# A change to a kernel

A Trainium2 kernel in Tile. Each change is traced through the code before it is run; then its result is given, and at the end why.

## The inputs

From the reference program:

~~~python
D_MODEL = 1024
BATCH = 1
SEQ = 256
DEPTH = 2
N_Q_HEADS = 8
N_KV_HEADS = 2
HEAD_DIM = 128
Q_GROUP = N_Q_HEADS // N_KV_HEADS
ATTN_WIDTH = N_Q_HEADS * HEAD_DIM
KV_WIDTH = N_KV_HEADS * HEAD_DIM
ROPE_AXIS_DIM = HEAD_DIM // 2
ROPE_THETA = 10000.0
GRID_W = 64
Q_BLOCK = 128
LRU_WIDTH = D_MODEL
LRU_BLOCKS = 8
LRU_BLOCK_W = LRU_WIDTH // LRU_BLOCKS
CONV_WIDTH = 4
CONV_PAD_LEFT = 2
CONV_PAD_RIGHT = 1
LRU_C = 8.0
N_BRANCHES = 2
IN_WIDTH = ATTN_WIDTH + 2 * KV_WIDTH + 2 * LRU_WIDTH + N_BRANCHES * D_MODEL
D_FF = 2816
N_EXPERTS = 8
TOP_K = 2
EXPERT_FF = 3584
N_DENSE = (DEPTH + 1) // 2
N_MOE = DEPTH // 2
N_MOD = 6
NORM_EPS = 1e-6
kernel_name = "hybrid_rglru_gqa_axialrope_moe_encoder"
~~~

The reference program's inputs, by name, type and shape:

~~~text
x: float32 [1, 256, 1024]
c: float32 [1, 1024]
w_mod: float32 [2, 1024, 6144]
b_mod: float32 [2, 6144]
w_in: float32 [2, 1024, 5632]
q_norm_gain: float32 [2, 128]
k_norm_gain: float32 [2, 128]
conv_w: float32 [2, 4, 1024]
conv_b: float32 [2, 1024]
lru_w_a: float32 [2, 2, 8, 128, 128]
lru_b_a: float32 [2, 2, 1024]
lru_w_x: float32 [2, 2, 8, 128, 128]
lru_b_x: float32 [2, 2, 1024]
lru_lambda: float32 [2, 2, 1024]
w_o_attn: float32 [2, 1024, 1024]
w_o_lru: float32 [2, 1024, 1024]
w_out: float32 [2, 1024, 1024]
ffn_w_gate: float32 [1, 1024, 2816]
ffn_w_up: float32 [1, 1024, 2816]
ffn_w_down: float32 [1, 2816, 1024]
router_w: float32 [1, 1024, 8]
router_b: float32 [1, 8]
moe_w_gate: float32 [1, 8, 1024, 3584]
moe_w_up: float32 [1, 8, 1024, 3584]
moe_w_down: float32 [1, 8, 3584, 1024]
final_gain: float32 [1024]
~~~

## The kernel

This version passes the check below. Parts that the changes do not touch are left out, as marked.

~~~python
import contextlib
import numpy as np
import concourse.bass as bass
import concourse.tile as tile
from concourse import mybir
from concourse.bass import ds
F32 = mybir.dt.float32
F32R = mybir.dt.float32r
I32 = mybir.dt.int32
U32 = mybir.dt.uint32
AF = mybir.ActivationFunctionType
OP = mybir.AluOpType
AX = mybir.AxisListType
T = 256
D = 1024
ND = D // 128
IN_W = 5632
D_FF = 2816
NE = 8
E_FF = 3584
EPS = 1e-6
GRID_W = 64
_CW, _CB, _BA, _BX, _LAM, _BM = 0, 32, 40, 56, 72, 88
_LV = 136
_VC = 2 * _LV
_VR = _VC + 8
NV = _VR + 64
_ID, _IOTA = 0, 128
NC_ = 256
def trunk(tc, a, out, dbg=None):
    nc = tc.nc
    ctx = contextlib.ExitStack()
    cst = ctx.enter_context(tc.tile_pool(name="cst", bufs=1))
    wts = ctx.enter_context(tc.tile_pool(name="wts", bufs=1))
    act = ctx.enter_context(tc.tile_pool(name="act", bufs=1))
    psp = ctx.enter_context(tc.tile_pool(name="psp", bufs=1, space=bass.MemoryType.PSUM))
    ctx.enter_context(tc.manual_schedule())
    V, S, PE, G = nc.vector, nc.scalar, nc.tensor, nc.gpsimd
    def place3(dt):
        return wts.tile([128, 2048], dt, name="raw3", tag="raw3", bufs=1)
    raws = [place3(F32) if i == 3 else wts.tile([128, 2048], F32, name=f"raw{i}") for i in range(7)]
    wls = [wts.tile([128, 2048], F32R, name=f"wl{i}") for i in range(2)]
    SLOTS = {"rawa": raws[:3], "lru": raws[4:6], "mod": raws[5:], "mod1": raws[6:], "first": raws[1:],
             "wh": [wts.tile([128, 2048], F32R, name=f"wh{i}") for i in range(3)],
             "wl": wls}
    turn = {n: 0 for n in [*SLOTS, "wla", "raw"]}
    def slot(n):
        turn[n] += 1
        return SLOTS[n][(turn[n] - 1) % len(SLOTS[n])]
    BUFS = {"big": 7, "big2": 1, "t4k": 4, "t2k": 5, "t1k": 3, "cs": 2, "rsq": 2, "smq": 2}
    def buf(tag, shape, dt=F32, name=None):
        return act.tile(list(shape), dt, name=name or tag, tag=tag, bufs=BUFS.get(tag, 1))
    def big(name, dt=F32, shape=(128, ND, T)):
        return buf("big", shape, dt, name)
    def pm(name, shape):
        return psp.tile(shape, F32, name=name, tag="m", bufs=4)
    def pd(name, shape):
        return psp.tile(shape, F32, name=name, tag="d", bufs=4)
    def axpy(m, r, w):
        V.scalar_tensor_tensor(out=m, in0=r, scalar=w, in1=m, op0=OP.mult, op1=OP.add)
    def load(src, tag, q=None):
        r = slot(tag)
        (q or nc.sync).dma_start(out=r, in_=src)
        return r
    def split_act(hi, lo, src):
        S.copy(hi, src)
        V.tensor_tensor(out=lo, in0=src, in1=hi.bitcast(F32), op=OP.subtract)
# ... lines 68 to 71 left out
        def __init__(self, src, mm_hi, mm_lo, post=None):
            self.src, self.mm_hi, self.mm_lo, self.post = src, mm_hi, mm_lo, post
    class Run:
        def __init__(self, units, raw, wl, nxt=(), carry=((), {}, {}), engs=(V,)):
            self.units, self.tag, self.wl, self.nxt, self.engs = units, raw, wl, nxt, engs
            self.la = len(SLOTS[wl]) - 1
            self.ahead = self.la + 1 + len(SLOTS[raw])
            self.pe_at, self.ev_at = {}, {}
            self.raw, self.hi, self.lo = list(carry[0]), dict(carry[1]), dict(carry[2])
            self.i = 0
        def total(self):
            return len(self.units) + len(self.nxt)
        def carry(self):
            n = len(self.units)
            return (self.raw[n:],) + tuple({j - n: v for j, v in d.items() if j >= n} for d in (self.hi, self.lo))
        def at(self, u, pe=None, ev=None):
            if pe:
                self.pe_at.setdefault(u, []).append(pe)
            if ev:
                self.ev_at.setdefault(u, []).append(ev)
        def defer(self, pe=None, ev=None, d=1):
            self.at(self.i + d, pe, ev)
        def loads(self, upto):
            while len(self.raw) < min(upto, self.total()):
                j, n = len(self.raw), len(self.units)
                self.raw.append(load(self.units[j].src if j < n else self.nxt[j - n], self.tag))
        def make_hi(self, j):
            if j < self.total() and j not in self.hi:
                self.hi[j] = slot("wh")
                S.copy(self.hi[j], self.raw[j])
        def make_lo(self, j):
            if j < self.total() and j not in self.lo:
                self.lo[j] = slot(self.wl)
                self.engs[j % len(self.engs)].tensor_tensor(out=self.lo[j], in0=self.raw[j], in1=self.hi[j].bitcast(F32), op=OP.subtract)
        def start(self):
            self.loads(len(SLOTS[self.tag]))
            for j in range(self.la + 1):
                self.make_hi(j)
            for j in range(self.la):
                self.make_lo(j)
        def go(self, upto=None):
            upto = len(self.units) if upto is None else upto
            while self.i < upto:
                i = self.i
# ... lines 116 to 118 left out
                if u.pre:
                    u.pre()
                self.make_hi(i + self.la)
                if self.la < 2:
                    self.make_hi(i + self.la + 1)
                self.make_lo(i + self.la)
                self.loads(i + self.ahead)
                u.mm_hi(self.hi[i])
                if not u.keep:
                    self.make_hi(i + self.la + 1)
                for f in self.pe_at.pop(i, []):
                    f()
                u.mm_lo(self.lo[i])
                if not u.mm_last:
                    self.make_hi(i + self.la + 1)
                for f in self.ev_at.pop(i, []):
                    f()
# ... lines 136 to 138 left out
    vec = cst.tile([128, NV], F32, name="vec")
    nc.sync.dma_start(out=vec, in_=a["vecs"])
    xT = cst.tile([128, ND, T], F32, name="xT")
    con = cst.tile([128, NC_], F32, name="con")
    ones = cst.tile([128, 128], F32, name="ones")
    V.memset(ones, 1.0)
    eps = cst.tile([128, 1], F32, name="eps")
# ... lines 146 to 148 left out
    cact = cst.tile([128, 8], F32, name="cact")
    modc = [cst.tile([128, 48], F32, name=f"modc{l}") for l in range(2)]
    g2row = cst.tile([128, D], F32, name="g2row")
    class Mod:
        def __init__(self, l, i, row=False, bank=pd):
            self.l, self.i, self.row, self.bank = l, i, row, bank
            self.r = [None, None]
        def load1(self, hv, q=None, tag="mod"):
            self.r[hv] = load(a["w_mod"][self.l, self.i, hv], tag, q)
        def acc(self, k):
            r = self.r[k // 4][:, (k % 4) * 512:(k % 4 + 1) * 512]
            if k == 0:
                self.m = buf("macc", [128, 512])
                G.tensor_tensor(out=self.m, in0=r, in1=cact[:, 0:1].to_broadcast([128, 512]), op=OP.mult)
            elif k < 4:
                G.tensor_tensor(out=r, in0=r, in1=cact[:, k:k + 1].to_broadcast([128, 512]), op=OP.mult)
                G.tensor_tensor(out=self.m, in0=self.m, in1=r, op=OP.add)
            else:
                axpy(self.m, r, cact[:, k:k + 1])
        def half0(self):
            r = [self.r[0][:, k * 512:(k + 1) * 512] for k in range(4)]
            self.m = buf("t4k", [128, 512], name="macc1")
            V.tensor_scalar(self.m, r[0], cact[:, 0:1], None, op0=OP.mult)
            axpy(self.m, r[1], cact[:, 1:2])
            for k in (2, 3):
                S.activation(r[k], r[k], AF.Identity, scale=cact[:, k:k + 1])
            G.tensor_tensor(out=r[2], in0=r[2], in1=r[3], op=OP.add)
        def half1(self):
            V.tensor_tensor(out=self.m, in0=self.m, in1=self.r[0][:, 1024:1536], op=OP.add)
            r = [self.r[1][:, k * 512:(k + 1) * 512] for k in range(4)]
            S.activation(r[3], r[3], AF.Identity, scale=cact[:, 7:8])
            for k in range(3):
                axpy(self.m, r[k], cact[:, 4 + k:5 + k])
            V.tensor_tensor(out=self.m, in0=self.m, in1=r[3], op=OP.add)
        def sums(self):
            if self.row:
                self.p = self.bank("modrow", [128, 512])
                PE.matmul(self.p, ones, self.m, start=True, stop=True)
                return
            self.p = self.bank("modp", [128, 4])
            for j in range(4):
                PE.matmul(self.p[:, j:j + 1], self.m[:, j * 128:(j + 1) * 128], ones[:, 0:1], start=True, stop=True)
        def done(self):
            l, i, p = self.l, self.i, self.p
            if self.row:
                h = (i - 10) * 512
                V.tensor_tensor(out=g2row[:, h:h + 512], in0=p, in1=g2row[:, h:h + 512], op=OP.add)
                return
            c = modc[l][:, 4 * i:4 * i + 4]
            b = vec[:, l * _LV + _BM + 4 * i:l * _LV + _BM + 4 * i + 4]
            part = i // 2
            V.scalar_tensor_tensor(out=c, in0=p, scalar=1.0 if part in (1, 4) else 0.0, in1=b, op0=OP.add, op1=OP.add)
            if part == 2:
                V.tensor_scalar(c, c, 0.5, None, op0=OP.mult)
    def mod_task(run, u0, m, n, tag="mod", late=0):
        run.at(u0 - 1, ev=lambda: m.load1(0, G, tag))
        run.at(u0 - 1 + (n // 2 if tag == "mod1" else 0), ev=lambda: m.load1(1, G, tag))
        for k in range(8):
            run.at(u0 if k < 4 else u0 + n - 1, ev=lambda k=k: m.acc(k))
        run.at(u0 + n + late, pe=m.sums, ev=m.done)
    def modcol(l, part, f):
        return modc[l][:, part * 8 + f:part * 8 + f + 1]
    def rsqrt(y, x, scale, eng=V, tag="rq"):
        n = x.shape[1]
        m = buf(tag + "m", [128, 8])[:, 0:n]
        u = buf(tag + "u", [128, 8])[:, 0:n]
        V.tensor_scalar(m, x, scale, EPS, op0=OP.mult, op1=OP.add)
        yi = y.bitcast(I32)
        V.tensor_scalar(yi, m.bitcast(I32), 1, None, op0=OP.logical_shift_right)
        V.tensor_scalar(yi, yi, -1.0, float(0x5f3759df), op0=OP.mult, op1=OP.add)
        for _ in range(3):
            eng.tensor_tensor(out=u, in0=y, in1=y, op=OP.mult)
            if eng is V:
                V.scalar_tensor_tensor(out=u, in0=u, scalar=-0.5, in1=m, op0=OP.mult, op1=OP.mult)
                V.scalar_tensor_tensor(out=y, in0=u, scalar=1.5, in1=y, op0=OP.add, op1=OP.mult)
            else:
                eng.tensor_tensor(out=u, in0=u, in1=m, op=OP.mult)
                eng.tensor_scalar(u, u, -0.5, 1.5, op0=OP.mult, op1=OP.add)
                eng.tensor_tensor(out=y, in0=y, in1=u, op=OP.mult)
    class Norm:
        def __init__(self, bank=pd, rw=None):
            self.p, self.bank, self.rw = None, bank, rw
        def square(self, f):
            sq = buf("t1k", [128, T], name="sq")
            S.activation(sq, xT[:, f, :], AF.Square)
            return sq
        def sums(self, f, sq, n=ND):
            if self.p is None:
                self.p = self.bank("ssq", [128, 9, 2])
            kw = dict(stop=(f == n - 1), skip_group_check=True)
            for t in range(2):
                PE.matmul(self.p[:, 8, t:t + 1], sq[:, t * 128:(t + 1) * 128], ones[:, 0:1],
                          start=(f == 0 and t == 0), **kw)
                if self.rw:
                    PE.matmul(self.p[:, 0:8, t], xT[:, f, t * 128:(t + 1) * 128], self.rw()[:, f, :], start=False, **kw)
        def table(self):
            d = buf("sqt", [128, 1])
            S.activation(d, eps, AF.Sqrt)
        def root(self):
            p = self.p[:, 8, :]
            self.rs = y = buf("rs", [128, 2])
            m, u = buf("rqm", [128, 2]), buf("rqu", [128, 2])
            S.activation(y, p, AF.Sqrt, scale=1.0 / D, bias=eps)
            V.tensor_scalar(m, p, 1.0 / D, EPS, op0=OP.mult, op1=OP.add)
            V.reciprocal(y, y)
            V.tensor_tensor(out=u, in0=y, in1=y, op=OP.mult)
            V.scalar_tensor_tensor(out=u, in0=u, scalar=-0.5, in1=m, op0=OP.mult, op1=OP.mult)
            V.scalar_tensor_tensor(out=y, in0=u, scalar=1.5, in1=y, op0=OP.add, op1=OP.mult)
        def scale(self, bank):
            self.root()
            dg = buf("t1k", [128, 2, 128], name="dg")
            V.tensor_tensor(out=dg, in0=ident[:, None, :].to_broadcast([128, 2, 128]),
                            in1=self.rs[:, :, None].to_broadcast([128, 2, 128]), op=OP.mult)
            self.rb = bank("rb", [128, T])
            PE.matmul(self.rb, ones, dg.rearrange("p t n -> p (t n)"), start=True, stop=True)
        def split(self, l, sh, sc):
            self.hh, self.hl = big("hh", F32R), big("hl", F32R)
            self.part(l, sh, sc, range(ND))()
            return self.hh, self.hl
        def part(self, l, sh, sc, fs, late=4):
            prev = []
            def low():
                f, h = prev.pop(0)
                V.scalar_tensor_tensor(out=self.hl[:, f, :], in0=h, scalar=modcol(l, sh, f),
                                       in1=self.hh[:, f, :].bitcast(F32), op0=OP.add, op1=OP.subtract)
            def lows():
                while prev:
                    low()
            for f in fs:
                h = buf("t2k", [128, T], name="h")
                V.scalar_tensor_tensor(out=h, in0=xT[:, f, :], scalar=modcol(l, sc, f), in1=self.rb,
                                       op0=OP.mult, op1=OP.mult)
                S.activation(self.hh[:, f, :], h, AF.Identity, bias=modcol(l, sh, f))
                prev.append((f, h))
                if len(prev) == late:
                    low()
            return lows
    def unit_T(src, x, use, last=False, new=False):
        st = {}
        kw = dict(skip_group_check=True)
        def part(fs, w, parts, first):
            w = w.rearrange("p (k f) -> p k f", k=ND)
            for k in range(ND):
                for f in fs:
                    for v, xv in enumerate(parts):
                        PE.matmul(st["p"][f][:, 0, :], w[:, k, f * 128:(f + 1) * 128], xv[:, k, :],
                                  start=(f == fs[0] and k == 0 and v == 0 and first), stop=(not first and k == ND - 1), **kw)
        def mm_hi(w):
            st["w"] = w
            if last:
                st["p"] = [pm("gt", [128, 1, T]), pm("gt", [128, 1, T])]
            else:
                p = pm("gt", [128, 2, T])
                st["p"] = [p[:, 0:1, :], p[:, 1:2, :]]
                st["all"] = p
            xh, xl = x()
            part((0,) if last else (0, 1), w, (xh,) if new else (xh, xl), True)
        def mm_lo(w):
            xh, xl = x()
            if last:
                part((0,), w, (xh,), False)
                use(st["p"][0], 0)
                part((1,), st["w"], (xh, xl), True)
                part((1,), w, (xh,), False)
                use(st["p"][1], 1)
                return
            part((0, 1), w, (xh,), False)
            if new:
                part((0, 1), st["w"], (xl,), False)
        un = Unit(src, mm_hi, mm_lo, None if last else lambda: use(st["all"]))
        un.keep, un.mm_last = last or new, last
        return un
    def units_tok(src, x, use):
        st = {}
        def half(hv):
            def go(w, parts, first, last):
                for kk in range(4):
                    for t in range(2):
                        for v, xv in enumerate(parts):
                            PE.matmul(st["p"][t], xv[:, 4 * hv + kk, t * 128:(t + 1) * 128], w[:, kk * 512:(kk + 1) * 512],
                                      start=(first and kk == 0 and v == 0), stop=(last and kk == 3))
            def mm_hi(w):
                if hv == 0:
                    st["p"] = [pm("gk", [128, 512]) for _ in range(2)]
                go(w, x(), hv == 0, False)
            def mm_lo(w):
                go(w, x()[:1], False, hv == 1)
            return Unit(src[hv], mm_hi, mm_lo, (lambda: use(st["p"])) if hv else None)
        return [half(0), half(1)]
    MIX = 34
    def mixer(l, nrm, run, U):
        vb = l * _LV
        M = {}
        w_T, w_tok = a["w_in_T"][l], a["w_in_tok"][l]
        units = run.units
        def h():
            return M["hh"], M["hl"]
        def tiny():
            lam = vec[:, vb + _LAM:vb + _LAM + 16]
            sp = buf("rt", [128, 6, 16], name="sp")
            ab, z, s2, q, k4, nk4 = (sp[:, j, :] for j in range(6))
            V.scalar_tensor_tensor(out=ab, in0=lam, scalar=-1.0, in1=lam, op0=OP.mult, op1=OP.max)
            S.activation(z, ab, AF.Exp, scale=-1.0)
            V.tensor_scalar(s2, z, 2.0, None, op0=OP.add)
            V.reciprocal(s2, s2)
            V.tensor_tensor(out=s2, in0=s2, in1=z, op=OP.mult)
            V.tensor_tensor(out=z, in0=s2, in1=s2, op=OP.mult)
            V.tensor_scalar(q, z, 1.0 / 17, 1.0 / 15, op0=OP.mult, op1=OP.add)
            for j in (13, 11, 9, 7, 5, 3, 1):
                V.tensor_tensor(out=q, in0=q, in1=z, op=OP.mult)
                V.tensor_scalar(q, q, 1.0 / j, None, op0=OP.add)
            V.scalar_tensor_tensor(out=q, in0=q, scalar=2.0, in1=s2, op0=OP.mult, op1=OP.mult)
            V.tensor_scalar(s2, lam, -1.0, 0.0, op0=OP.mult, op1=OP.max)
            V.tensor_tensor(out=q, in0=q, in1=s2, op=OP.add)
            V.tensor_scalar(nk4, q, -4.0, None, op0=OP.mult)
            V.tensor_scalar(q, q, 2.0, None, op0=OP.mult)
            bh = buf("bh", [128, 32])
            V.tensor_scalar(bh, vec[:, vb + _BA:vb + _BA + 32], 0.5, None, op0=OP.mult)
            M["nk4"], M["k2"], M["bh"] = nk4, q, bh
        def tables():
            cs = buf("t2k", [128, 2, 256], name="cs")
            gn = buf("t1k", [128, 2, 128], name="gn")
            nc.sync.dma_start(out=cs, in_=a["cossin"])
# ... lines 372 to 399 left out
        def lru(hf, u_load, u_gate, u_scan):
            n0 = 4 * hf
            K = {}
            def fetch():
                K["w"] = load(a["lru_w"][l, hf], "lru").rearrange("p (g e n j) -> p g e n j", g=2, e=2, n=4)
            def gate_pe(e, j):
                def go():
                    p = K["p", e, j] = pd("gate", [128, 2, T])
                    for g in range(2):
                        PE.matmul(p[:, g, :], K["w"][:, g, e, j, :], M["xc"][:, n0 + j, :], start=True, stop=True)
                return go
# ... lines 411 to 428 left out
            def root():
                for e in range(2):
                    tr, ti, la = K[e]
                    S.activation(tr, tr, AF.Sqrt)
                    V.scalar_tensor_tensor(out=tr, in0=la, scalar=1.0, in1=tr, op0=OP.add, op1=OP.mult)
            def scan(e):
                def go():
# ... lines 436 to 439 left out
                    V.scalar_tensor_tensor(out=ti, in0=tr, scalar=0.5, in1=ti, op0=OP.mult, op1=OP.mult)
                    edge = 0 if e == 0 else T - 1
                    V.memset(la[:, :, edge:edge + 1], 0.0)
                    af, uf = la.rearrange("p n t -> p (n t)"), ti.rearrange("p n t -> p (n t)")
                    if e == 0:
                        V.tensor_tensor_scan(out=hs.rearrange("p n t -> p (n t)"), data0=af, data1=uf,
                                             initial=0.0, op0=OP.mult, op1=OP.add)
                    else:
                        V.tensor_tensor_scan(out=tr.rearrange("p n t -> p (n t)")[:, ::-1], data0=af[:, ::-1],
                                             data1=uf[:, ::-1], initial=0.0, op0=OP.mult, op1=OP.add)
# ... lines 450 to 458 left out
        def rope(p, n, g, t, ss):
            sq = buf("t2k", [128, n, 128], name="qsq")
            o = buf("t2k", [128, n, 128], name="qr")
            u = buf("t2k", [128, n, 128], name="qu")
            ts = slice(t * 128, (t + 1) * 128)
            tab = M["tab"]
            p3 = p.rearrange("p (n i) -> p n i", n=n)
            S.activation(sq, p3, AF.Square)
            p5 = p.rearrange("p (n x s i) -> p n x s i", n=n, x=2, s=2)
            u5 = u.rearrange("p n (x s i) -> p n x s i", x=2, s=2)
# ... lines 469 to 473 left out
            G.tensor_tensor(out=o, in0=o, in1=u, op=OP.add)
            V.tensor_reduce(out=ss, in_=sq, axis=AX.X, op=OP.add)
            return o
        def use_kv(p):
# ... lines 478 to 482 left out
            for t in range(2):
                os.append(rope(p[t][:, 0:256], 2, 1, t, sm[:, 2 * t:2 * t + 2]))
                S.copy(M["vt"][:, t, :], p[t][:, 256:512])
            rk = buf("rsk", [128, 4])
# ... lines 487 to 489 left out
            def pe():
                M["kp"] = pd("kTp", [128, 2, T])
                for t in range(2):
                    for g in range(2):
                        PE.transpose(M["kp"][:, g, t * 128:(t + 1) * 128], os[t][:, g, :], ident)
            run.defer(pe, lambda: S.copy(M["kT"], M["kp"]), d=2)
        def use_q(c):
            def use(p):
                if c == 0:
                    M["qT"] = big("qT")
                sq = buf("smq", [128, 2, 4])
                def one(t):
                    o = rope(p[t], 4, 0, t, sq[:, t, :])
                    P = {}
                    def pe():
                        P["p"] = pd("qTp", [128, 4, 128])
                        for j in range(4):
                            PE.transpose(P["p"][:, j, :], o[:, j, :], ident)
                    def ev():
                        S.copy(M["qT"][:, 4 * c:4 * c + 4, t * 128:(t + 1) * 128], P["p"])
                        if t == 1:
                            r = M["rq", c] = buf("rsq", [128, 8])
                            rsqrt(r, sq.rearrange("p t h -> p (t h)"), 1.0 / 128, G, "rp")
                            G.tensor_scalar(r, r, 128.0 ** -0.5, None, op0=OP.mult)
                    run.defer(pe, ev, d=2)
# ... lines 515 to 517 left out
        def heads(h0, u):
            g, c = h0 // 4, h0 // 4
            H = {}
            hs = (0, 1)
            def scores():
                for n in hs:
                    H["s", n] = pd("score", [128, 2, T])
                    for t in range(2):
                        PE.matmul(H["s", n][:, t, :], M["qT"][:, h0 + n, t * 128:(t + 1) * 128], M["kT"][:, g, :],
                                  start=True, stop=True)
            def softmax():
                sc = buf("sc", [128, 3, 2, 2])
                rq = M["rq", c].rearrange("p (t h) -> p t h", t=2)[:, :, h0 % 4:h0 % 4 + 2]
                for n in hs:
                    V.tensor_reduce(out=sc[:, 0, :, n], in_=H["s", n], axis=AX.X, op=OP.max)
                V.scalar_tensor_tensor(out=sc[:, 1], in0=sc[:, 0], scalar=-1.0, in1=rq, op0=OP.mult, op1=OP.mult)
                for n in hs:
                    pr = H["p", n] = buf("t2k", [128, 2, T], name="pr")
                    for t in range(2):
                        S.activation(pr[:, t, :], H["s", n][:, t, :], AF.Exp, scale=rq[:, t, n:n + 1],
                                     bias=sc[:, 1, t, n:n + 1], accum_out=sc[:, 2, t, n:n + 1])
                V.reciprocal(sc[:, 2], sc[:, 2])
                for t in range(2):
                    V.tensor_scalar(H["p", 0][:, t, :], H["p", 0][:, t, :], sc[:, 2, t, 0:1], None, op0=OP.mult)
                p = H["p", 1]
                G.tensor_tensor(out=p, in0=p, in1=sc[:, 2, :, 1:2].to_broadcast([128, 2, T]), op=OP.mult)
            def turn_pe():
                for n in hs:
                    H["t", n] = pm("prT", [128, 2, T])
                    for t in range(2):
                        for k in range(2):
                            PE.transpose(H["t", n][:, k, t * 128:(t + 1) * 128],
                                         H["p", n][:, t, k * 128:(k + 1) * 128], ident)
            def turn_ev():
                for n in hs:
                    H["pT", n] = buf("t2k", [128, 2, T], name="pT")
                    S.copy(H["pT", n], H["t", n])
            def values_pe():
                H["y"] = pd("yat", [128, 2, T])
                for n in hs:
                    for k in range(2):
                        PE.matmul(H["y"][:, n, :], M["vt"][:, k, g * 128:(g + 1) * 128], H["pT", n][:, k, :],
                                  start=(k == 0), stop=(k == 1))
            def values_ev():
                if h0 == 0:
                    M["ah"], M["al"] = big("ah", F32R), buf("big2", [128, ND, T], F32R, "al")
                split_act(M["ah"][:, h0:h0 + 2, :], M["al"][:, h0:h0 + 2, :], H["y"])
# ... lines 565 to 567 left out
        def use_gate(n, b):
            def use(p):
                if b == 0:
                    M[n] = big(n)
                S.activation(M[n][:, 2 * b:2 * b + 2, :], p, AF.Tanh, scale=0.5)
            return use
        def use_xg(b):
            def use(p):
                if b == 0:
                    M["yh"], M["yl"] = big("yh", F32R), big("yl", F32R)
                fs = slice(2 * b, 2 * b + 2)
                ge = buf("t2k", [128, 2, T], name="ge")
                S.activation(ge, p, AF.Gelu_apprx_tanh)
                V.tensor_tensor(out=ge, in0=ge, in1=M["hs"][:, fs, :], op=OP.mult)
                split_act(M["yh"][:, fs, :], M["yl"][:, fs, :], ge)
            return use
        def use_olru(b):
            def use(p):
                g = M["gl"][:, 2 * b:2 * b + 2, :]
                V.scalar_tensor_tensor(out=g, in0=g, scalar=1.0, in1=p, op0=OP.add, op1=OP.mult)
            return use
        def use_oattn(b):
            def use(p):
                if b == 0:
                    M["mh"], M["ml"] = big("mh", F32R), big("ml", F32R)
                fs = slice(2 * b, 2 * b + 2)
                g = M["ga"][:, fs, :]
                V.scalar_tensor_tensor(out=g, in0=g, scalar=1.0, in1=p, op0=OP.add, op1=OP.mult)
                V.tensor_tensor(out=g, in0=g, in1=M["gl"][:, fs, :], op=OP.add)
                split_act(M["mh"][:, fs, :], M["ml"][:, fs, :], g)
            return use
        n2 = Norm(rw=(lambda: R["rw"]) if l else None)
        def use_out(b):
            sq = [None, None]
            def one(p, j):
                f = 2 * b + j
                V.scalar_tensor_tensor(out=xT[:, f, :], in0=p, scalar=modcol(l, 2, f),
                                       in1=xT[:, f, :], op0=OP.mult, op1=OP.add)
                sq[j] = n2.square(f)
            def pe():
                for j in range(2):
                    n2.sums(2 * b + j, sq[j])
            def use(p):
                one(p[:, 0, :], 0)
                one(p[:, 1, :], 1)
                run.defer(pe, d=0)
            def use_last(p, j):
                one(p[:, 0, :], j)
                if j:
                    pe()
            return use if b < 3 else use_last
        first = len(units)
        units += [unit_T(w_T[b], h, use_xr(b), new=(b == 0)) for b in range(4)]
# ... lines 621 to 630 left out
        def pre():
            if l:
                nrm.scale(pd)
                nrm.split(1, 0, 1)
            M["hh"], M["hl"] = nrm.hh, nrm.hl
        units[U].pre = pre
        run.at(U + 31, ev=n2.table)
        if l:
            run.at(U - 20, ev=tiny)
        else:
            n2.tiny = tiny
        run.at(U + 6, ev=tables)
# ... lines 643 to 652 left out
    FFN = 33
    def ffn(nrm, run, U):
        M = {}
        NB = D_FF // 256
        units = run.units
        n1 = Norm(pm)
        def h():
            return M["hh"], M["hl"]
        def use_gate(b):
            def use(p):
                M["g", b] = p
            return use
        def use_up(b):
            def use(p):
                sg = buf("t2k", [128, 2, T], name="sg")
                Ah, Al = (buf("t2k", [128, 2, T], F32R, "A" + v) for v in "hl")
                S.activation(sg, M["g", b], AF.Silu)
                V.tensor_tensor(out=sg, in0=sg, in1=p, op=OP.mult)
                split_act(Ah, Al, sg)
                M["A", b] = Ah, Al
            return use
        def unit_down(b):
            st = {}
            last = b == NB - 1
            def go(v, w, i, dt):
                PE.matmul(M["dac"][dt // 2][:, dt % 2, :], w[:, i * D + dt * 128:i * D + (dt + 1) * 128],
                          M["A", b][v][:, i, :], start=(v == 0 and not st.get("lo") and b == 0 and i == 0 and dt % 2 == 0),
                          stop=(last and i == 1 and bool(st.get("lo"))), skip_group_check=True)
            def mm_hi(w):
                if b == 0:
                    M["dac"] = [pd("dacc", [128, 2, T]) for _ in range(4)]
                st["w"] = w
                if not last:
                    for v in range(2):
                        for i in range(2):
                            for dt in range(ND):
                                go(v, w, i, dt)
            def mm_lo(w):
                if last:
                    for dt in range(ND):
# ... lines 693 to 699 left out
                        if dt % 2:
                            out(dt - 1)
                            out(dt)
                    for f, sq in st["sq"]:
                        n1.sums(f, sq)
                    return
                st["lo"] = True
# ... lines 707 to 709 left out
            def out(f):
                V.scalar_tensor_tensor(out=xT[:, f, :], in0=M["dac"][f // 2][:, f % 2, :], scalar=modcol(0, 5, f),
                                       in1=xT[:, f, :], op0=OP.mult, op1=OP.add)
                st["sq"] = st.get("sq", []) + [(f, n1.square(f))]
                if f > 2:
                    n1.sums(*st["sq"].pop(0))
            un = Unit(a["ffn_w_down"][b], mm_hi, mm_lo)
            un.keep = un.mm_last = last
            return un
        first = len(units)
        for b in range(NB):
            units.append(unit_T(a["ffn_w_gate"][b], h, use_gate(b), new=(b == 0)))
            units.append(unit_T(a["ffn_w_up"][b], h, use_up(b)))
            if b:
                units.append(unit_down(b - 1))
        units.append(unit_down(NB - 1))
        assert len(units) == first + FFN and first == U
        def pre():
            nrm.scale(pd)
            M["hh"], M["hl"] = nrm.split(0, 3, 4)
        units[U].pre = pre
        run.at(U + FFN - 1, pe=n1.table)
        return n1
    NF = E_FF // 512
    SRC = [[] for _ in range(NE)]
# ... lines 735 to 741 left out
    R = {}
    def router_pe():
        rw = vec[:, _VR:_VR + 64].rearrange("p (k e) -> p k e", k=ND)
        t = buf("t1k", [128, 8, 8], name="rwt")
        c = buf("rwc", [128, 8])
        V.tensor_tensor(out=t.rearrange("p e k -> p k e"), in0=rw,
                        in1=modc[1][:, 24:32][:, :, None].to_broadcast([128, 8, 8]), op=OP.mult)
        V.tensor_reduce(out=c, in_=t, axis=AX.X, op=OP.add)
        V.tensor_tensor(out=rw, in0=rw, in1=modc[1][:, 32:40][:, :, None].to_broadcast([128, 8, 8]), op=OP.mult)
        R["rw"] = rw
        R["p"] = pd("rbias", [128, 8])
        PE.matmul(R["p"], ones, c, start=True, stop=True)
    def router_ev():
        R["b"] = buf("rb", [128, 8])
        V.tensor_tensor(out=R["b"], in0=R["p"], in1=rbrow, op=OP.add)
    router = router_pe, router_ev
    def begin0():
        R["tri"] = buf("t2k", [128, 128], name="tri")
        nc.sync.dma_start(out=R["tri"], in_=a["tri"])
        R["first"].loads(3)
    def begin():
        first = R["first"]
        SLOTS["raw"][6] = place3(F32)
        SLOTS["wlm"] = [wls[0], big("wlg", F32R, (128, 2048)), wls[1]]
        turn["wlm"] = 0
        first.wl, first.engs = "wlm", (V, G)
        first.make_hi(0)
        first.loads(7)
        first.make_hi(1)
    def begin2():
        first = R["first"]
        first.make_lo(0)
        first.make_lo(1)
        first.loads(9)
    def moe(nrm):
# ... lines 777 to 779 left out
        def to_rows(t, q):
            p = pm("rows", [128, 4, 128])
            for j in range(4):
                PE.transpose(p[:, j, :], xT[:, 4 * q + j, t * 128:(t + 1) * 128], ident)
            S.copy(acc[:, t, q * 512:(q + 1) * 512], p.rearrange("p a b -> p (a b)"))
# ... lines 785 to 788 left out
        for t in range(2):
            S.activation(th[:, t, :], acc[:, t, :], AF.Identity, scale=nrm.rs[:, t:t + 1])
        first.make_hi(2)
        lg = buf("lg", [128, 2, 8])
        rt = buf("rt", [128, 2, 8, 8])
# ... lines 794 to 797 left out
        def f1(t):
            V.scalar_tensor_tensor(out=lg[:, t, :], in0=nrm.p[:, 0:8, t], scalar=nrm.rs[:, t:t + 1], in1=R["b"],
                                   op0=OP.mult, op1=OP.add)
        def f2(t):
            V.max(out=mx[:, t, :], in_=lg[:, t, :])
        def f3(t):
            V.max_index(out=ix[:, t, :], in_max=mx[:, t, :], in_values=lg[:, t, :])
        def f4(t):
            V.tensor_copy(fx[:, t, :], ix[:, t, :])
        def f5(t):
            V.tensor_scalar(sel[:, t, :], iota[:, 0:8], fx[:, t, 0:1], None, op0=OP.is_equal)
            V.tensor_scalar(m1[:, t, :], iota[:, 0:8], fx[:, t, 1:2], None, op0=OP.is_equal)
        def f6(t):
            V.tensor_tensor(out=tm[:, t, :], in0=sel[:, t, :], in1=m1[:, t, :], op=OP.add)
# ... lines 812 to 827 left out
        def weights():
            V.tensor_scalar(pw[:, :, 0:1], pw[:, :, 1:2], 1.0, None, op0=OP.add)
            V.reciprocal(pw[:, :, 0:1], pw[:, :, 0:1])
            V.tensor_tensor(out=pw[:, :, 1:2], in0=pw[:, :, 1:2], in1=pw[:, :, 0:1], op=OP.mult)
            for t in range(2):
                V.tensor_scalar(cw[:, t, :], sel[:, t, :], pw[:, t, 0:1], None, op0=OP.mult)
                V.scalar_tensor_tensor(out=cw[:, t, :], in0=m1[:, t, :], scalar=pw[:, t, 1:2], in1=cw[:, t, :],
                                       op0=OP.mult, op1=OP.add)
        def select(o, e, off):
            for t in range(2):
                V.tensor_scalar(o[:, t, :], iota, float(off), pos[:, t, e:e + 1], op0=OP.add, op1=OP.is_equal)
        def gather(oh, xg, xp, q):
            n = 128 if xg is not None else 64
            p = pm("gat", [128, 4, n])
            for j in range(4):
# ... lines 843 to 847 left out
            def ev():
                m = buf("t2k", [128, 4, 128], name="gm")[:, :, 0:n]
                for j in range(4):
                    V.tensor_scalar(m[:, j, :], p[:, j, :], modcol(1, 4, 4 * q + j), modcol(1, 3, 4 * q + j), op0=OP.mult, op1=OP.add)
                if xg is not None:
                    split_act(xg[:, 0, qs, :], xg[:, 1, qs, :], m)
                    if xp is not None:
                        for v in range(2):
                            (S.copy if v == 0 else V.tensor_copy)(xp[:, qs, 64 * v:64 * v + 64], xg[:, v, qs, 0:64].bitcast(F32))
                else:
                    split_act(xp[:, qs, 0:64], xp[:, qs, 64:128], m)
            return ev
        def back(oh, e, packed):
# ... lines 861 to 865 left out
            K = {}
            def pe():
                K["pt"] = pm("ohT", [128, 3, 128])
                for t in range(2):
                    PE.transpose(K["pt"][:, t, :], ohf[:, t, :], ident)
                for t in range(2):
                    PE.matmul(K["pt"][:, 2, 0:1], ohf[:, t, :], cw[:, t, e:e + 1], start=(t == 0), stop=(t == 1))
            def ev():
                K["ohT"] = buf("t1k", [128, 2, 128], F32R, "ohT")
                S.copy(K["ohT"], K["pt"][:, 0:2, :])
                K["cs"] = buf("cs", [128, 1])
                V.tensor_copy(K["cs"], K["pt"][:, 2, 0:1])
            return K, pe, ev
        def expert(e, blocks, ahead, carry):
            nb = len(blocks)
            Y = [[None, None] for _ in blocks]
            E = {}
            def mmb(o, x, k, packed, w, last, start, stop):
                if packed:
                    PE.matmul(o, x[:, k, :], w, start=start and not last, stop=stop and last)
                elif last:
                    PE.matmul(o, x[:, 0, k, :], w, start=False, stop=stop)
                else:
                    PE.matmul(o, x[:, 0, k, :], w, start=start, stop=False)
                    PE.matmul(o, x[:, 1, k, :], w, start=False, stop=False)
            def unit_in(s, m, hv):
                def go(w, last):
                    if hv == 0 and not last:
                        E[s, m] = [pm("egu", [128, 512]) for _ in blocks]
                    for bi, (oh, xg, packed) in enumerate(blocks):
                        for kk in range(4):
                            k = 4 * hv + kk
                            mmb(E[s, m][bi], xg, k, packed, w[:, kk * 512:(kk + 1) * 512], last, k == 0, k == ND - 1)
                return Unit(None, lambda w: go(w, False), lambda w: go(w, True),
                            (lambda: silu(s)) if m and hv else None)
            def silu(s):
                As = []
                for bi, (oh, xg, packed) in enumerate(blocks):
                    pg, pu = E[s, 0][bi], E[s, 1][bi]
                    A = buf("t2k", [128, 512], name="A")
                    if packed:
# ... lines 907 to 911 left out
                        G.tensor_tensor(out=A[0:64, :], in0=A[0:64, :], in1=gu[:, 1, :], op=OP.mult)
                    else:
                        S.activation(A, pg, AF.Silu)
                        V.tensor_tensor(out=A, in0=A, in1=pu, op=OP.mult)
                    As.append(A)
                P = {}
                def pe():
                    for bi, (oh, xg, packed) in enumerate(blocks):
                        n = 64 if packed else 128
                        P[bi] = pm("aT", [128, 4, n])
                        for j in range(4):
                            PE.transpose(P[bi][:, j, :], As[bi][0:n, j * 128:(j + 1) * 128], ident[0:n, 0:n])
                def ev():
                    out = []
                    for bi, (oh, xg, packed) in enumerate(blocks):
                        if packed:
                            Ah = buf("t4k", [128, 4, 2, 64], F32R, "Ap4")
                            split_act(Ah[:, :, 0], Ah[:, :, 1], P[bi])
                            out.append(Ah.rearrange("p j v s -> p j (v s)"))
                        else:
                            Ah = buf("t4k", [128, 2, 4, 128], F32R, "Ah4")
                            split_act(Ah[:, 0], Ah[:, 1], P[bi])
                            out.append(Ah)
                    E["A", s] = out
                run.defer(pe, ev)
            def unit_down(s, hv):
                def go(w, last):
                    for bi, (oh, xg, packed) in enumerate(blocks):
                        if s == 0 and hv == 0 and not last:
                            Y[bi] = [pd("Y", [128, 512]) for _ in range(2)]
                        for i in range(2):
                            j = 2 * hv + i
                            for c in range(2):
                                cc = slice(i * D + c * 512, i * D + (c + 1) * 512)
                                mmb(Y[bi][c], E["A", s][bi], j, packed, w[:, cc], last,
                                    s == 0 and j == 0, s == NF - 1 and j == 3)
                return Unit(None, lambda w: go(w, False), lambda w: go(w, True))
# ... lines 949 to 956 left out
            assert len(units) == len(SRC[e])
            run = Run(units, "raw", "wlm", SRC[e + 1] if e + 1 < NE else (), carry, (V, V, G))
            dpos = [8 + 6 * s for s in range(NF - 1)]
            bk = []
            def backs():
                for oh, xg, packed in blocks:
                    K, pe, ev = back(oh, e, packed)
                    bk.append(K)
                    run.defer(pe, ev)
            if ahead:
# ... lines 967 to 969 left out
                    def pe(n=n, f=f):
                        E["ga", n] = f()
# ... lines 972 to 974 left out
            for bi in range(nb):
                K = bk[bi]
                yh, yl = (buf("t4k", [128, D], F32R, "Y" + v) for v in "hl")
                for c in range(2):
                    cc = slice(c * 512, (c + 1) * 512)
                    ys = buf("t2k", [128, 512], name="Ys")
                    V.scalar_tensor_tensor(out=ys, in0=Y[bi][c], scalar=K["cs"], in1=g2row[:, cc], op0=OP.mult, op1=OP.mult)
                    split_act(yh[:, cc], yl[:, cc], ys)
# ... lines 983 to 988 left out
        def new_xg():
            return act.tile([128, 2, ND, 128], F32R, name="xg", tag="big", bufs=BUFS["big"])
# ... lines 991 to 996 left out
        weights()
        carry = (first.raw, first.hi, first.lo)
        for e in range(NE):
            xp = xpair[:, e % 2]
            ahead = None
            if e + 1 < NE:
                on, xn = ohs[:, (e + 1) % 2], new_xg()
                G.memset(on[:, 0, 0:2].bitcast(F32), 0.0)
                G.memset(xn[:, 0, 0, 0:2].bitcast(F32), 0.0)
                ahead = (lambda: select(on, e + 1, 0),
                         [lambda q=q: gather(on, xn, xpair[:, (e + 1) % 2], q) for q in range(2)])
            def more(packed):
                o2 = buf("t1k", [128, 2, 128], F32R, "oh2")
                select(o2, e, 128)
                x2 = buf("t4k", [128, ND, 128], F32R, "xp2") if packed else buf("big2", [128, 2, ND, 128], F32R, "xg2")
                for q in range(2):
                    gather(o2, None if packed else x2, x2 if packed else None, q)()
                return o2, x2, packed
            t0 = dict(turn)
            def branch(blocks):
                turn.update(t0)
                return expert(e, blocks(), ahead, carry)
            with tc.If(cnt[e] > 128) as big_e:
                with tc.If(cnt[e] > 192) as huge_e:
                    branch(lambda: [(oh, xg, False), more(False)])
                with huge_e.Else():
                    branch(lambda: [(oh, xg, False), more(True)])
            with big_e.Else():
                with tc.If(cnt[e] > 64) as mid_e:
                    branch(lambda: [(oh, xg, False)])
                with mid_e.Else():
                    left = branch(lambda: [(oh, xp, True)])
            carry = left
            if e + 1 < NE:
                xg, oh = xn, on
        fgrow = buf("t4k", [128, D], name="fgrow")
        nc.sync.dma_start(out=fgrow, in_=a["final_gain"][None, :].partition_broadcast(128))
        fs, rs = buf("fs", [128, 2]), buf("rs", [128, 2])
        for t in range(2):
            sq = buf("t4k", [128, D], name="fsq")
            S.activation(sq, acc[:, t, :], AF.Square, accum_out=fs[:, t:t + 1])
        rsqrt(rs, fs, 1.0 / D)
        for t in range(2):
            V.scalar_tensor_tensor(out=acc[:, t, :], in0=acc[:, t, :], scalar=rs[:, t:t + 1], in1=fgrow,
                                   op0=OP.mult, op1=OP.mult)
            nc.sync.dma_start(out=out[0, t * 128:(t + 1) * 128, :], in_=acc[:, t, :])
    start = [Mod(0, i) for i in range(4)]
    for hv in range(2):
        start[0].load1(hv, tag="first")
    S.activation(cact, vec[:, _VC:_VC + 8], AF.Silu)
    SLOTS["wla"] = wls + [None]
    run = Run([], "rawa", "wla")
    SLOTS["raw"] = raws[4:] + raws[:3] + [None]
    R["first"] = Run([], "raw", "wl", SRC[0])
    n1 = Norm(pm)
    n2 = mixer(0, n1, run, 0)
    MODS = ((6, 6, "mod1"), (12, 5, "mod1"), (18, 3, "mod"), (21, 3, "mod"), (25, 3, "mod"), (28, 3, "mod"))
    n3 = ffn(n2, run, MIX)
    n4 = mixer(1, n3, run, MIX + FFN)
    for n, (u, k, tag) in enumerate(MODS):
        mod_task(run, u, Mod(0, 4 + n), k, tag)
    for n, (l, i) in enumerate([(0, 10), (0, 11), (1, 0), (1, 1), (1, 2), (1, 3), (1, 4), (1, 5)]):
        mod_task(run, MIX + 1 + 4 * n - (n == 7), Mod(l, i, bank=pm), 3, late=1)
    for n, (u, k, tag) in enumerate(MODS):
        mod_task(run, MIX + FFN + u, Mod(1, 6 + n, row=(n >= 4)), k, tag)
    n1.hh, n1.hl = big("hh", F32R), big("hl", F32R)
    c0, c1, c2, c3 = (start[i] for i in (0, 2, 1, 3))
    def fetch(m):
        for hv in range(2):
            m.load1(hv, tag="first")
    fetch(c1)
    nc.sync.dma_start(out=xT, in_=a["xT"])
    nc.sync.dma_start(out=con, in_=a["consts"])
    fetch(c2)
    n2.tiny()
    c0.half0()
    c0.half1()
    c0.sums()
    fetch(c3)
    c1.half0()
    c1.half1()
    c1.sums()
    run.loads(1)
    c0.done()
    sq = big("sq")
    S.activation(sq, xT, AF.Square)
    G.tensor_tensor(out=sq[:, 0:4, :], in0=sq[:, 0:4, :], in1=sq[:, 4:8, :], op=OP.add)
    for f in range(4):
        n1.sums(f, sq[:, f, :], 4)
    c2.half0()
    c1.done()
    c2.half1()
    n1.scale(pm)
    c2.sums()
    c3.half0()
    lows = n1.part(0, 0, 1, range(4), 5)
    c3.half1()
    c3.sums()
    c2.done()
    run.make_hi(0)
    lows()
    c3.done()
    lows = n1.part(0, 0, 1, range(4, 8), 5)
    SLOTS["wla"][2] = place3(F32R)
    turn["wla"] = 0
    run.loads(3)
    run.engs = (G,)
    run.make_lo(0)
    run.engs = (V,)
    lows()
    run.start()
    nc.sync.dma_start(out=g2row, in_=a["b_mod"][1:2, 5 * D:6 * D].partition_broadcast(128))
    rbrow = cst.tile([128, 8], F32, name="rbrow")
    nc.sync.dma_start(out=rbrow, in_=a["router_b"][0:1, :].partition_broadcast(128))
    if dbg:
        run.go(MIX)
        dbg("x0a", xT)
        run.go(MIX + FFN)
        dbg("x0b", xT)
    run.go()
    if dbg:
        dbg("x1a", xT)
    moe(n4)
    ctx.close()
_PLAIN = ["b_mod", "q_norm_gain", "k_norm_gain", "router_b", "final_gain"]
def _by_cols(w):
    b = w.shape[:-2]
    w = w.reshape(b + (ND, 128, w.shape[-1] // 256, 256))
    return np.ascontiguousarray(np.moveaxis(w, -2, -4).swapaxes(-3, -2)).reshape(b + (-1, 128, 2048))
def _by_depth(w):
    b = w.shape[:-2]
    w = w.reshape(b + (2, 4, 128, w.shape[-1] // 512, 512))
    return np.ascontiguousarray(np.moveaxis(w, -2, -5).swapaxes(-3, -2)).reshape(b + (-1, 2, 128, 2048))
def _by_rows(w):
    b = w.shape[:-2]
    w = w.reshape(b + (w.shape[-2] // 256, 2, 128, D))
    return np.ascontiguousarray(w.swapaxes(-3, -2)).reshape(b + (-1, 128, 2048))
def _cols(v):
    v = np.asarray(v)
    return np.ascontiguousarray(v.reshape(-1, ND, 128).transpose(2, 0, 1).reshape(128, -1))
def _layout(inputs):
    g = {k: np.asarray(v) for k, v in inputs.items()}
    arrays = {n: np.ascontiguousarray(g[n]) for n in _PLAIN}
    arrays["w_mod"] = _by_depth(g["w_mod"])
    arrays["w_in_tok"] = _by_depth(g["w_in"][:, :, :1536])
    arrays["w_in_T"] = _by_cols(g["w_in"][:, :, 1536:])
    for n in ("w_o_attn", "w_o_lru", "w_out"):
        arrays[n] = _by_cols(g[n])
    lw = np.stack([g["lru_w_a"], g["lru_w_x"]], 1).reshape(2, 2, 2, 2, 4, 128, 128)
    arrays["lru_w"] = np.ascontiguousarray(lw.transpose(0, 3, 5, 1, 2, 4, 6)).reshape(2, 2, 128, 2048)
    for n in ("gate", "up"):
        arrays["ffn_w_" + n] = _by_cols(g["ffn_w_" + n][0])
        arrays["moe_w_" + n] = _by_depth(g["moe_w_" + n][0]).reshape(NE, -1, 128, 2048)
    arrays["ffn_w_down"] = _by_rows(g["ffn_w_down"][0])
    arrays["moe_w_down"] = _by_rows(g["moe_w_down"][0])
    parts = []
    for l in range(2):
        for n in ("conv_w", "conv_b", "lru_b_a", "lru_b_x", "lru_lambda", "b_mod"):
            parts.append(_cols(g[n][l]))
    parts.append(_cols(g["c"]))
    parts.append(np.ascontiguousarray(g["router_w"][0].reshape(ND, 128, NE).transpose(1, 0, 2).reshape(128, -1)))
    arrays["vecs"] = np.concatenate(parts, axis=1)
    arrays["xT"] = np.ascontiguousarray(g["x"][0].T.reshape(ND, 128, T).transpose(1, 0, 2))
    con = np.zeros((128, NC_), np.float32)
    i = np.arange(128)
    con[:, _ID:_ID + 128] = np.eye(128)
    arrays["tri"] = (i[:, None] < i[None, :]).astype(np.float32)
    con[:, _IOTA:_IOTA + 128] = i[None, :]
    pos = np.arange(T)
    inv = np.exp(np.float32(-np.log(10000.0)) * (np.float32(2.0) * np.arange(32, dtype=np.float32) / np.float32(64))).astype(np.float32)
    ang = np.stack([(pos // GRID_W).astype(np.float32)[:, None] * inv, (pos % GRID_W).astype(np.float32)[:, None] * inv], 1)
    cos = np.cos(ang.astype(np.float64))[:, :, None, :] * np.ones((1, 1, 2, 1))
    sin = np.sin(ang.astype(np.float64))[:, :, None, :] * np.array([-1.0, 1.0])[None, None, :, None]
    tb = np.stack([cos, sin]).reshape(2, 2, 128, 128).transpose(2, 0, 1, 3)
    arrays["cossin"] = np.ascontiguousarray(tb.astype(np.float32)).reshape(128, 2, 256)
    arrays["consts"] = con
    return arrays
def kernel(**inputs):
    import concourse.bacc as bacc
    from concourse.bass_utils import run_bass_kernel_spmd
    arrays = _layout(inputs)
    nc = bacc.Bacc("TRN2", target_bir_lowering=False, num_devices=1)
    aps = {n: nc.dram_tensor(f"in_{n}_dram", v.shape, mybir.dt.from_np(v.dtype), kind="ExternalInput").ap()
           for n, v in arrays.items()}
    out = nc.dram_tensor("out_0_dram", (1, T, D), F32, kind="ExternalOutput").ap()
    with tile.TileContext(nc) as tc:
        trunk(tc, aps, out)
    r = run_bass_kernel_spmd(nc, [{f"in_{n}_dram": v for n, v in arrays.items()}], core_ids=[0])
    return r.results[0]["out_0_dram"]
~~~

## The check

Each version is built for the chip and then run in the instruction-level simulator with its race detector on. The run must end, and the outputs must be finite and agree with the reference within bounds. A version can fail by a data race, a semaphore race, a deadlock, NaN or inf, wrong values, a read of memory that it has not written, or a refusal by the build. The simulator fills memory that was never written with NaN and refuses most reads of bytes that still belong to an earlier tile. Tile gives a tile its slot at its first write; tiles of one tag take their slots in the order in which the code first writes them, while other ready work may be reordered; a deadlock over slots is found when the kernel is built.

## Change 1, to the kernel above

~~~diff
--- before.py
+++ after.py
@@ -265,7 +265,7 @@
             self.hh, self.hl = big("hh", F32R), big("hl", F32R)
             self.part(l, sh, sc, range(ND))()
             return self.hh, self.hl
-        def part(self, l, sh, sc, fs, late=4):
+        def part(self, l, sh, sc, fs, late=4, room=None):
             prev = []
             def low():
                 f, h = prev.pop(0)
@@ -275,7 +275,7 @@
                 while prev:
                     low()
             for f in fs:
-                h = buf("t2k", [128, T], name="h")
+                h = room[:, f, :] if room is not None else buf("t2k", [128, T], name="h")
                 V.scalar_tensor_tensor(out=h, in0=xT[:, f, :], scalar=modcol(l, sc, f), in1=self.rb,
                                        op0=OP.mult, op1=OP.mult)
                 S.activation(self.hh[:, f, :], h, AF.Identity, bias=modcol(l, sh, f))
@@ -1084,26 +1084,26 @@
     for f in range(4):
         n1.sums(f, sq[:, f, :], 4)
     c2.half0()
-    c1.done()
     c2.half1()
     n1.scale(pm)
     c2.sums()
     c3.half0()
-    lows = n1.part(0, 0, 1, range(4), 5)
     c3.half1()
     c3.sums()
+    c1.done()
+    lows = [n1.part(0, 0, 1, range(4), 9, sq)]
+    run.make_hi(0)
     c2.done()
-    run.make_hi(0)
-    lows()
     c3.done()
-    lows = n1.part(0, 0, 1, range(4, 8), 5)
+    lows.append(n1.part(0, 0, 1, range(4, 8), 9, sq))
     SLOTS["wla"][2] = place3(F32R)
     turn["wla"] = 0
     run.loads(3)
     run.engs = (G,)
     run.make_lo(0)
     run.engs = (V,)
-    lows()
+    for f in lows:
+        f()
     run.start()
     nc.sync.dma_start(out=g2row, in_=a["b_mod"][1:2, 5 * D:6 * D].partition_broadcast(128))
     rbrow = cst.tile([128, 8], F32, name="rbrow")
~~~

### Trace

1. The hunks in order.
 - `part` gains `room=None`.
 - `h` becomes `room[:, f, :]` when a room is given, otherwise a `t2k` tile as before.
 - In the start sequence `c1.done()` moves behind `c3.sums()`. The first `part` moves behind `c1.done()`, takes `late=9` and room `sq`, and its closure goes into a list. `run.make_hi(0)` now precedes `c2.done()`, and the first `lows()` is dropped there.
 - The second `part` also takes 9 and `sq`, and its closure is appended.
 - Both closures run after `run.make_lo(0)`. Touched are the `big` tile `sq`, tag `t2k` (fewer tiles), four `modp` banks of tag `d`, and the `rb` bank of tag `m`.

2. Which columns does each `part` read, and are they written? `c0, c1, c2, c3` are `start[0], start[2], start[1], start[3]`. `done` writes `modc[0][:, 4*i:4*i+4]`: c0 writes 0..3, c1 writes 8..11, c2 writes 4..7, c3 writes 12..15. `modcol(0, part, f)` is column `part*8+f`. The first `part` (f 0..3) reads scale columns 8..11 and shift columns 0..3. `c0.done()` stands before `sq` is made, and `c1.done()` is now directly before `part`. The second (f 4..7) reads 12..15 and 4..7; `c2.done()` and `c3.done()` both stand before it. The closures read shift columns 0..7, all written by then.

3. Does the later `c1.done()` strain PSUM? `pd` has 4 buffers. c0, c1, c2 and c3 each take one `modp`, in that order, so four tiles suffice even if none is released. c0's is read before c2's is written. Tag `m` holds `ssq` and `rb`, 2 of 4. Every tile fills its own bank, so `c1.done()` reading on VectorE while TensorE runs `c2.sums` or `c3.sums` involves different banks. No slot wait arises.

4. Is `sq` still in use when `h` is written into it? `sq` is [128, 8, 256] fp32. ScalarE writes all of it, GpSimd reads 0..7 and writes 0..3, and `n1.sums(f, sq[:, f, :], 4)` reads 0..3 on TensorE. VectorE then overwrites 0..3, later 4..7. These are write-after-read pairs on one tile, whose accesses Tile tracks and guards by semaphore. Moreover `n1.scale(pm)` calls `root`, which reads `self.p`, the result of those sums; `rb` comes after that, and every `h` reads `rb`. So the sums and the GpSimd add beneath them are complete along the data path as well. No code reads the squares afterwards.

5. Do the deferred `h` values survive? With `late=9`, `len(prev) == late` is never met: each call appends four. Each call has its own `prev`, with slices 0..3 and 4..7. The second call writes 4..7, disjoint from the first's. At the closures, f=0 reads `sq[:, 0, :]`, `hh[:, 0, :]` and writes `hl[:, 0, :]`; f=3 and f=7 behave alike. Each `sq` slice is written once as `h` by VectorE, read by the ScalarE Identity, then read by `low`. `prev.pop(0)` keeps h and f paired.

6. Operand legality: `h` has shape [128, 256], fp32, SBUF, as the `t2k` version had. In `scalar_tensor_tensor` the inputs are `xT` (SBUF) and `rb` (PSUM), a single PSUM tensor input. In `low`, both inputs are SBUF and start at partition 0.

7. Could `sq` living longer lock the `big` pool? Tag `big` has 7 slots; `hh`, `hl` and `sq` take three. No other `big` tile is created before the closures, and the mixer's come from callbacks during `run.go()`. The last access to `sq` is therefore emitted before any later tile needs its slot. `t2k` loses 8 early tiles, which only eases its five slots.

8. Raw slots: "first" is `raws[1:]`, so c0 uses 1,2; c1 3,4; c2 5,6; c3 1,2. `place3(F32R)` reuses raw3, last read by `c1.half0`/`half1`, well earlier. `run.loads(3)` fills raws 1 and 2, after `c3.half1`. `run.make_hi(0)` copies raw 0, loaded by `run.loads(1)`, and `make_lo(0)` on GpSimd needs `hi[0]`, made before it.

9. Queue cycles: VectorE's `c3.half1` waits on GpSimd's `half0` add, which waits on ScalarE's two scalings, all written earlier. ScalarE's Identities wait on VectorE's earlier `h`. Every wait points backwards.

10. First reads of `hl`: unit 0 has `new=True` and reads it late in `mm_lo`; the closures precede `run.start()`. `for f in lows` rebinds the outer `f`; the printed closures bind their own. The left-out bodies are not needed here.

11. Weighing: the arithmetic is unchanged and no space is added. The riskiest new access is the write of `h` over `sq`, closed by `root` reading the sums before `rb` exists and by Tile's tracking of that tile. The second risk, column order, is closed by `c1.done()` directly before the first `part`. The forecast is that the version passes.

Verdict before the run: it passes the check (chance of passing: 94 in 100).

### Result

The version passed the check.

## Why change 1 passed

A near version read memory that it had not written, or went out of bounds:

~~~text
RuntimeError: Attempt to read data for sbuf tensor modc0_90 (id: 24) accessed memory that's uninitialized
~~~

From that version to this one:

~~~diff
--- before.py
+++ after.py
@@ -1091,8 +1091,8 @@
     c3.half1()
     c3.sums()
-    c2.done()
+    c1.done()
     lows = [n1.part(0, 0, 1, range(4), 9, sq)]
     run.make_hi(0)
-    c1.done()
+    c2.done()
     c3.done()
     lows.append(n1.part(0, 0, 1, range(4, 8), 9, sq))
~~~

The place that breaks most easily is the order of the `done` calls around the first `part`. The tuple `(start[i] for i in (0, 2, 1, 3))` makes `c1` the block with i = 2. Its `done` writes `modc[l][:, 4 * i:4 * i + 4]`, columns 8 to 11 of `modc[0]`. `n1.part(0, 0, 1, range(4), 9, sq)` reads `modcol(l, sc, f)` with sc = 1 and f = 0 to 3, which is columns 8 to 11. In this version `c1.done()` stands directly before that call.

The near version had `c2.done()` there, which writes columns 4 to 7, and `c1.done()` only after `run.make_hi(0)`. The first `scalar_tensor_tensor` then read columns that nothing had written. The message names `modc0_90` as uninitialized. The message gives no instruction, but in the printed start sequence this is the only read of `modc[0]` that comes before its columns are written.

The deciding rule comes from the code and the message: Tile tracks accesses in the order written, so a write placed after a read cannot serve it. The shift columns 4 to 7 are needed later, by the second `part` and the closures, so `c2.done()` may follow. The reuse of `sq` is safe because `rb` depends on `root`, which reads the finished sums, and Tile orders the accesses to that tile.

The trace in hindsight. Step 2 decided it: it mapped each `done` to its columns and matched them to the reads of both `part` calls, which is exactly where the near version failed. Steps 4 and 5 closed the other new risk, `h` written over `sq`, with `late=9` leaving four entries in each `prev`.

Recounted: three `big` tiles of 7, four `modp` tiles of 4, eight `t2k` tiles fewer, and raws 1,2 then 3,4 then 5,6 then 1,2.

The pass settles that the start sequence builds without a slot deadlock and reads nothing unwritten in the simulator. A chip run of it is not run. The trace named no second fault. Only step 7 touches left-out lines, where it says that the mixer's `big` tiles come from callbacks during `run.go()`.

To carry over. When calls that fill slices of a shared constant tile are reordered around a reader, work out which columns each call writes, through any permuted names, and check that every column the reader indexes is written above it.
